# A change to a kernel

A Trainium2 kernel in Tile. Each change is traced through the code before it is run; then its result is given, and at the end why.

## The inputs

From the reference program:

~~~python
D_MODEL = 2048
BATCH = 1
SEQ = 256
DEPTH = 1
DEC_BATCH = 8
DEC_SEQ = 4
PAST_LEN = 2048
PAGE_SIZE = 128
POOL_WINDOWS = (2, 4, 8, 16)
N_POOL_GROUPS = len(POOL_WINDOWS)
POOL_GROUP = D_MODEL // 16
POOL_WIDTH = N_POOL_GROUPS * POOL_GROUP
POOL_BUF = max(POOL_WINDOWS) - 1
CONV_WIDTH = D_MODEL // 2
CONV_K = 3
CONV_BUF = CONV_K - 1
CHUNK = 128
N_SGU_GROUPS = 4
SGU_GROUP = D_MODEL // 16
SGU_WIDTH = N_SGU_GROUPS * SGU_GROUP
N_BRANCH = 3
D_FF = 4 * D_MODEL
N_MOD = 6
EPS = 1e-6
OFF_POOL = 0
OFF_CONV = OFF_POOL + POOL_WIDTH
OFF_SGU = OFF_CONV + 3 * CONV_WIDTH
OFF_GATE = OFF_SGU + 2 * SGU_WIDTH
N_IN = OFF_GATE + N_BRANCH * D_MODEL
kernel_name = "hybrid_pool_conv_sgu_decoder_step"
_drawn_inputs = setup_inputs
def setup_inputs(seed: int = 0) -> dict:
    key = jax.random.key(seed)
    ks = jax.random.split(key, 24)
    f32 = jnp.float32
    nrm = lambda k, shape, s: jax.random.normal(k, shape, f32) * s
    return {
        "x_prompt": nrm(ks[0], (BATCH, SEQ, D_MODEL), 1.0),
        "x_sample": nrm(ks[1], (DEC_BATCH, DEC_SEQ, D_MODEL), 1.0),
        "state_pool": nrm(ks[2], (DEPTH, DEC_BATCH, POOL_BUF, POOL_WIDTH), 1.0),
        "state_conv": nrm(ks[3], (DEPTH, DEC_BATCH, CONV_BUF, CONV_WIDTH), 1.0),
        "c_prompt": nrm(ks[4], (BATCH, D_MODEL), 1.0),
        "c_sample": nrm(ks[5], (DEC_BATCH, D_MODEL), 1.0),
        "norm1": 1.0 + nrm(ks[6], (DEPTH, D_MODEL), 0.05),
        "norm2": 1.0 + nrm(ks[7], (DEPTH, D_MODEL), 0.05),
        "w_ada": nrm(ks[8], (DEPTH, D_MODEL, N_MOD * D_MODEL), 0.5 * D_MODEL ** -0.5),
        "b_ada": nrm(ks[9], (DEPTH, N_MOD * D_MODEL), 0.02),
        "w_in": nrm(ks[10], (DEPTH, D_MODEL, N_IN), D_MODEL ** -0.5),
        "w_pool_grp": nrm(ks[11], (DEPTH, N_POOL_GROUPS, POOL_GROUP, POOL_GROUP), POOL_GROUP ** -0.5),
        "pool_scale": 1.0 + nrm(ks[12], (DEPTH, POOL_WIDTH), 0.1),
        "w_conv": nrm(ks[13], (DEPTH, CONV_K, CONV_WIDTH), CONV_K ** -0.5),
        "sgu_norm": 1.0 + nrm(ks[14], (DEPTH, SGU_WIDTH), 0.05),
        "w_sgu": nrm(ks[15], (DEPTH, N_SGU_GROUPS, CHUNK, CHUNK), CHUNK ** -0.5),
        "b_sgu": 1.0 + nrm(ks[16], (DEPTH, N_SGU_GROUPS, CHUNK), 0.1),
        "w_br_pool": nrm(ks[17], (DEPTH, POOL_WIDTH, D_MODEL), POOL_WIDTH ** -0.5),
        "w_br_conv": nrm(ks[18], (DEPTH, CONV_WIDTH, D_MODEL), CONV_WIDTH ** -0.5),
        "w_br_sgu": nrm(ks[19], (DEPTH, SGU_WIDTH, D_MODEL), SGU_WIDTH ** -0.5),
        "w_out": nrm(ks[20], (DEPTH, D_MODEL, D_MODEL), D_MODEL ** -0.5),
        "w_ff1": nrm(ks[21], (DEPTH, D_MODEL, D_FF), D_MODEL ** -0.5),
        "w_ff2": nrm(ks[22], (DEPTH, D_FF, D_MODEL), D_FF ** -0.5),
        "final_norm": 1.0 + nrm(ks[23], (D_MODEL,), 0.05),
    }
def setup_inputs(seed=0):
    import zlib
    import numpy as np
    out = dict(_drawn_inputs(seed))
    spreads = {}
    factors = {'pool_scale': 3.845, 'b_sgu': 4.886, 'norm2': 3.189}
    for name, (base, spread) in spreads.items():
        noise = np.random.default_rng([zlib.crc32(name.encode()), seed]).standard_normal(out[name].shape)
        drawn = base * np.exp(spread * noise) if base else spread * noise
        out[name] = __import__('jax').numpy.asarray(drawn.astype(out[name].dtype))
    for name, factor in factors.items():
        out[name] = (out[name] * factor).astype(out[name].dtype)
    return out
~~~

## The kernel

This version passes the check below. Parts that the changes do not touch are left out, as marked.

~~~python
from contextlib import ExitStack
import concourse.bass as bass
import concourse.tile as tile
from concourse import mybir
from concourse.masks import make_identity
from concourse._compat import with_exitstack
F32 = mybir.dt.float32
F32R = mybir.dt.float32r
AF = mybir.ActivationFunctionType
ALU = mybir.AluOpType
AX = mybir.AxisListType
P = 128
D = 2048
KT = D // P
TP = 256
NS = 8
TS = 4
T = TP + NS * TS
NSEQ = NS + 1
TU = T + NSEQ + 1
EPS = 1e-6
OFF_P, OFF_XC, OFF_BC, OFF_CC, OFF_U, OFF_V, OFF_G = 0, 512, 1536, 2560, 3584, 4096, 4608
SQRT_2_PI = 0.7978845608028654
RAW = 9
LOOK_SPLIT = 3
@with_exitstack
def decoder_step(ctx: ExitStack, tc: tile.TileContext, A: dict, O: dict):
    nc = tc.nc
    V, S, G, PE = nc.vector, nc.scalar, nc.gpsimd, nc.tensor
    const = ctx.enter_context(tc.tile_pool(name="const", bufs=1))
    rawp = ctx.enter_context(tc.tile_pool(name="rawp", bufs=RAW))
    whp = ctx.enter_context(tc.tile_pool(name="whp", bufs=4))
    wlp = ctx.enter_context(tc.tile_pool(name="wlp", bufs=4))
    actp = ctx.enter_context(tc.tile_pool(name="actp", bufs=16))
    gp = ctx.enter_context(tc.tile_pool(name="gp", bufs=11))
    sp = ctx.enter_context(tc.tile_pool(name="sp", bufs=2))
    psA = ctx.enter_context(tc.tile_pool(name="psA", bufs=6, space=bass.MemoryType.PSUM))
    psB = ctx.enter_context(tc.tile_pool(name="psB", bufs=2, space=bass.MemoryType.PSUM))
    def raw(shape=(P, 2, 512)):
        return rawp.tile(list(shape), F32, tag="raw", name="raw")
    def gtile(shape=(P, 4, T)):
        return gp.tile(list(shape), F32, tag="g", name="g")
    def atile(dt=F32R, shape=(P, 4, TU)):
        return actp.tile(list(shape), dt, tag="act", name="act")
    def bankA():
        return psA.tile([P, 512], F32, tag="acc", name="acc")
    def bankB():
        return psB.tile([P, 512], F32, tag="misc", name="misc")
# ... lines 49 to 64 left out
    NB = 44
# ... lines 66 to 69 left out
    ident = const.tile([P, P], F32, name="ident")
    make_identity(nc, ident)
    ones = const.tile([P, P], F32, name="ones")
    V.memset(ones, 1.0)
    th = cc[0:72, 1, :]
    S.activation(out=th, in_=c72, func=AF.Tanh, scale=0.5)
    V.scalar_tensor_tensor(out=th, in0=th, scalar=1.0, in1=c72, op0=ALU.add, op1=ALU.mult)
    V.tensor_scalar_mul(th, th, 0.5)
    cT = const.tile([P, KT, 32], F32, name="cT")
# ... lines 79 to 81 left out
        PE.transpose(out=cps[:, hf * 72:hf * 72 + 72], in_=th[:, hf * P:(hf + 1) * P], identity=ident[:72, :72])
    V.tensor_copy(out=cT.rearrange("p (i h) s -> p h i s", h=2)[:, :, :, 0:NSEQ],
                  in_=cps[:, 0:144].rearrange("p (h s i) -> p h i s", h=2, i=8))
    vT = const.tile([P, P + NB], F32, name="vT")
    def prep_vec():
        vps = bankB()
        PE.transpose(out=vps[:, 0:P], in_=vecA, identity=ident)
        PE.transpose(out=vps[:, P:P + NB], in_=vecB, identity=ident[:NB, :NB])
        V.tensor_copy(out=vT, in_=vps[:, 0:P + NB])
    bT, n1T, n2T = vT[:, 0:96], vT[:, 96:112], vT[:, 112:128]
    psT, wcT, fnT = vT[:, 128:132], vT[:, 132:156], vT[:, 156:172]
    H = [None] * 4
    st = {}
    mod = const.tile([P, 6, KT, NSEQ], F32, name="mod")
    def mod_rows(m, k0, n):
        dst = mod[:, m, k0:k0 + n, :]
        V.tensor_tensor(out=dst, in0=dst, in1=bT[:, m * 16 + k0:m * 16 + k0 + n].unsqueeze(2).broadcast_to([P, n, NSEQ]),
                        op=ALU.add)
        if m in (1, 4):
            nT = n1T if m == 1 else n2T
            V.scalar_tensor_tensor(out=dst, in0=dst, scalar=1.0,
                                   in1=nT[:, k0:k0 + n].unsqueeze(2).broadcast_to([P, n, NSEQ]),
                                   op0=ALU.add, op1=ALU.mult)
    class AdaFirst:
        early, fenced = False, -1
        def __init__(self, st, t0, nt, steps):
            self.st, self.t0, self.nt, self.steps = st, t0, nt, steps
            self.nk = 8 // nt
            self.nraw = 2 * len(steps)
        def load(self):
            self.w = {}
            for i in self.steps:
                for m in range(2):
                    w = raw((P, self.nk, self.nt * P))
                    c0 = m * D + self.t0 * P
                    r0 = i * self.nk * P
                    nc.sync.dma_start(out=w, in_=A["w_ada"][0, r0:r0 + self.nk * P, c0:c0 + self.nt * P]
                                      .rearrange("(t p) n -> p t n", p=P))
                    self.w[i, m] = w
        def split(self):
            pass
        def mm(self):
# ... lines 124 to 133 left out
            if (self.steps[-1] + 1) * self.nk == KT:
                with tc.high_priority():
                    ev = sp.tile([P, 512], F32, tag="ev", name="ev", bufs=1)
                    st["ev"] = S.copy(out=ev[:, 0:self.nt * P], in_=acc).ins
                    self.finish(ev)
            return []
        def finish(self, ev):
            t0, nt = self.t0, self.nt
            tp = bankB()
# ... lines 143 to 152 left out
    def ada_first(t0, nt, per=2):
        s_ = {}
        return [AdaFirst(s_, t0, nt, list(range(i, i + per))) for i in range(0, 2 * nt, per)]
    class Ada:
        early, fenced = False, -1
        def __init__(self, st, m, kts):
            self.st, self.m, self.kts = st, m, kts
            self.nraw = 2 * len(kts)
        def load(self):
            self.w = {}
            for kt in self.kts:
                for hf in range(2):
                    w = raw((P, 1024))
                    c0 = self.m * D + hf * 1024
                    nc.sync.dma_start(out=w, in_=A["w_ada"][0, kt * P:(kt + 1) * P, c0:c0 + 1024])
                    self.w[kt, hf] = w
        def split(self):
            pass
        def mm(self):
            if self.kts[0] == 0:
                self.st["acc"] = bankB()
            acc = self.st["acc"]
            for kt in self.kts:
                for j in range(4):
                    PE.matmul(out=acc[32 * j:32 * j + 32, :], lhsT=cT[:, kt, :],
                              rhs=self.w[kt, j // 2][:, (j % 2) * 512:(j % 2 + 1) * 512],
                              start=kt == 0, stop=kt == KT - 1)
            if self.kts[-1] == KT - 1:
                ev = sp.tile([P, 512], F32, tag="ev", name="ev", bufs=1)
                S.copy(out=ev, in_=acc)
                return [(2, lambda: self.finish(ev))]
            return []
        def finish(self, ev):
            tp = bankB()
            for b in range(4):
                PE.transpose(out=tp[:, b * P:(b + 1) * P], in_=ev[:, b * P:(b + 1) * P], identity=ident)
            m = self.m
            V.tensor_copy(out=mod[:, m, :, :].rearrange("p (q b) s -> p q b s", b=4),
                          in_=tp.rearrange("p (b q s) -> p q b s", b=4, q=4)[:, :, :, 0:NSEQ])
            mod_rows(m, 0, KT)
    class Piece:
        nraw, early, fenced = 1, True, -1
        def __init__(self, st, src, k0, n0, kts, rhs, first, last, done, width=T):
            self.st, self.src, self.k0, self.n0, self.width = st, src, k0, n0, width
            self.kts, self.rhs, self.first, self.last, self.done = kts, rhs, first, last, done
            self.later, self.before, self.block = False, [], None
            self.after_act = self.after_vec = None
        def load(self):
            self.w = raw()
            nc.sync.dma_start(out=self.w, in_=self.src[self.k0:self.k0 + 256, self.n0:self.n0 + 512]
                              .rearrange("(t p) n -> p t n", p=P))
        def split(self):
            self.wh = whp.tile([P, 2, 512], F32R, tag="wh", name="wh")
            self.wl = wlp.tile([P, 2, 512], F32R, tag="wl", name="wl")
            with ExitStack() as order:
                for after in (self.after_act, self.after_vec):
                    if after:
                        order.enter_context(tc.issue_after(st[after]))
                S.copy(out=self.wh, in_=self.w)
                V.tensor_sub(out=self.wl, in0=self.w, in1=self.wh.bitcast(F32))
        def products(self, b):
            acc = self.st["acc"][b][:, 0:self.width]
            bs = slice(b * P, (b + 1) * P)
            for i, kt in enumerate(self.kts):
                xh, xl = self.rhs(kt)
                f, l = self.first and i == 0, self.last and i == 1
                PE.matmul(out=acc, lhsT=self.wh[:, i, bs], rhs=xh, start=f, stop=False)
                PE.matmul(out=acc, lhsT=self.wh[:, i, bs], rhs=xl, start=False, stop=False)
                st["pe"] = PE.matmul(out=acc, lhsT=self.wl[:, i, bs], rhs=xh, start=False, stop=l).ins
        def mm(self):
            if self.first:
                self.st["acc"] = [bankA() for _ in range(4)]
            if self.later:
# ... lines 226 to 234 left out
    def group(src, n0, kts, rhs, done, krow0=0, width=T):
        st = {}
        np_ = len(kts) // 2
        return [Piece(st, src, krow0 + i * 256, n0, kts[2 * i:2 * i + 2], rhs, i == 0, i == np_ - 1, done, width)
                for i in range(np_)]
    def chunked(src, n0, rhs, done, chunks):
        part = {}
        last = len(chunks) - 1
        def gather(c):
            def fn(ps):
                if c == 0:
                    part["t"] = atile(F32, (P, 4, T))
                t = part["t"]
                for b in range(4):
                    if c == 0:
                        S.copy(out=t[:, b, :], in_=ps[b])
                    else:
                        V.tensor_add(out=t[:, b, :], in0=ps[b], in1=t[:, b, :])
                if c == last:
                    return done([t[:, b, :] for b in range(4)], t)
            return fn
        return [group(src, n0, list(range(t0, t0 + nt)), rhs, gather(c), krow0=t0 * P)
                for c, (t0, nt) in enumerate(chunks)]
    class Call:
        nraw, early, fenced = 0, False, -1
        def __init__(self, fn, load=None):
            self.fn, self.ld = fn, load
        def load(self):
            if self.ld:
                self.ld()
        def split(self):
            pass
        def mm(self):
            return self.fn() or []
    def drive(items):
        pend = []
        nl = ns = held = 0
        for i, it in enumerate(items):
            while ns < min(len(items), i + LOOK_SPLIT):
                if items[ns].fenced > i:
# ... lines 275 to 289 left out
            if not it.early:
                held -= it.nraw
            again = True
            for h in pend:
                h[0] -= 1
            while again:
                again = False
                for h in list(pend):
                    if h[0] <= 0:
                        pend.remove(h)
                        for n in h[1]() or []:
                            pend.append([n[0], n[1]])
                        again = True
        while pend:
            h = min(pend, key=lambda z: z[0])
            pend.remove(h)
            for n in h[1]() or []:
                pend.append([n[0] + h[0], n[1]])
    def split_into(hi, lo, src, scale=None):
        if scale is None:
            S.copy(out=hi, in_=src)
            V.tensor_sub(out=lo, in0=src, in1=hi.bitcast(F32))
        else:
            S.mul(out=hi, in_=src, mul=scale)
            V.scalar_tensor_tensor(out=lo, in0=src, scalar=scale, in1=hi.bitcast(F32),
                                   op0=ALU.mult, op1=ALU.subtract)
    def split_act(src, scale=None):
        hi, lo = atile(), atile()
        split_into(hi[:, :, 0:T], lo[:, :, 0:T], src, scale)
        return hi, lo
    def rstd_of(out, parts, n, name):
        v = sp.tile([P, out.shape[1]], F32, tag=name + "v", name=name + "v", bufs=1)
        t = sp.tile([P, out.shape[1]], F32, tag=name + "t", name=name + "t", bufs=1)
        V.memset(v, 1.0)
        for rows, c0, c1, src in parts:
            V.tensor_scalar(out=v[:rows, c0:c1], in0=src, scalar1=1.0 / n, scalar2=EPS, op0=ALU.mult, op1=ALU.add)
        S.activation(out=t, in_=v, func=AF.Sqrt)
        V.reciprocal(out=out, in_=t)
        V.scalar_tensor_tensor(out=t, in0=out, scalar=-0.5, in1=out, op0=ALU.mult, op1=ALU.mult)
        V.tensor_mul(out=t, in0=t, in1=v)
        V.scalar_tensor_tensor(out=out, in0=t, scalar=1.5, in1=out, op0=ALU.add, op1=ALU.mult)
    TILES = ((0, 128), (128, 128), (256, 32))
    def bcast_rstd(rstd, bank):
        ps = bank()
        for t_, (c0, n) in enumerate(TILES):
            dg = sp.tile([P, P], F32, tag="diag", name="diag")
            V.tensor_scalar_mul(dg[:n, :n], ident[:n, :n], rstd[:n, t_:t_ + 1])
            PE.matmul(out=ps[:, c0:c0 + n], lhsT=ones[:n, :], rhs=dg[:n, :n], start=True, stop=True)
        bc = sp.tile([P, T], F32, tag="rbc", name="rbc", bufs=1)
        S.copy(out=bc, in_=ps[:, 0:T])
        return bc
    def modulated(dst, x, bc, q, ms, mh, b0=0, n=4):
# ... lines 342 to 344 left out
        def per_seq(m):
            return mod[:, m, k0:k0 + n, 1:NSEQ].unsqueeze(3).broadcast_to([P, n, NS, TS])
        for b in range(n):
            V.scalar_tensor_tensor(out=t[:, b, 0:TP], in0=x[:, b, 0:TP], scalar=mod[:, ms, k0 + b, 0:1],
                                   in1=bc[:, 0:TP], op0=ALU.mult, op1=ALU.mult)
        ts_ = t[:, :, TP:T]
        V.tensor_tensor(out=ts_, in0=x[:, :, TP:T], in1=bc[:, TP:T].unsqueeze(1).broadcast_to([P, n, NS * TS]),
                        op=ALU.mult)
        t4 = ts_.rearrange("p b (n i) -> p b n i", i=TS)
        V.tensor_tensor(out=t4, in0=t4, in1=per_seq(ms), op=ALU.mult)
        V.tensor_tensor(out=t4, in0=t4, in1=per_seq(mh), op=ALU.add)
        for b in range(n):
            S.activation(out=hi[:, b, 0:TP], in_=t[:, b, 0:TP], func=AF.Identity, bias=mod[:, mh, k0 + b, 0:1])
        after_act = S.copy(out=hi[:, :, TP:T], in_=ts_)
        for b in range(n):
            V.scalar_tensor_tensor(out=lo[:, b, 0:TP], in0=t[:, b, 0:TP], scalar=mod[:, mh, k0 + b, 0:1],
                                   in1=hi[:, b, 0:TP].bitcast(F32), op0=ALU.add, op1=ALU.subtract)
        after_vec = V.tensor_sub(out=lo[:, :, TP:T], in0=ts_, in1=hi[:, :, TP:T].bitcast(F32))
        return after_act.ins, after_vec.ins
    def residual(x, q, b, ps, mg, eng=None):
        kt = 4 * q + b
        V.scalar_tensor_tensor(out=x[:, b, 0:TP], in0=ps[:, 0:TP], scalar=mod[:, mg, kt, 0:1],
                               in1=x[:, b, 0:TP], op0=ALU.mult, op1=ALU.add)
        t = sp.tile([P, NS * TS], F32, tag="rt", name="rt", bufs=2)
        V.tensor_tensor(out=t.rearrange("p (n i) -> p n i", i=TS), in0=ps[:, TP:T].rearrange("p (n i) -> p n i", i=TS),
                        in1=mod[:, mg, kt, 1:NSEQ].unsqueeze(2).broadcast_to([P, NS, TS]), op=ALU.mult)
        (eng or G).tensor_add(out=x[:, b, TP:T], in0=x[:, b, TP:T], in1=t)
    X = [gtile() for _ in range(4)]
    ssx = const.tile([P, 3, 2], F32, name="ssx")
    V.memset(ssx, 1.0)
    def x_squares(hf):
        junk = gtile((P, 1024))
        for tt, (halves, rows) in enumerate(xs):
            S.activation(out=junk[:rows], in_=halves[hf][:rows], func=AF.Square, accum_out=ssx[:rows, tt, hf:hf + 1])
    def x_blocks(b0, b1, move):
        for b in range(b0, b1):
            acc = bankA()
            for tt, (halves, rows) in enumerate(xs):
                st["pe"] = PE.transpose(out=acc[:, tt * P:tt * P + rows],
                                        in_=halves[b // 8][:rows, (b % 8) * P:(b % 8 + 1) * P],
                                        identity=ident[:rows, :rows]).ins
            move(out=X[b // 4][:, b % 4, :], in_=acc[:, 0:T])
    def x_stats():
        ss1 = const.tile([P, 3], F32, name="ss1")
        V.tensor_reduce(out=ss1, in_=ssx, axis=AX.X, op=ALU.add)
        r1 = const.tile([P, 3], F32, name="r1")
        rstd_of(r1, [(P, 0, 3, ss1)], D, "n1")
        st["bc1"] = bcast_rstd(r1, bankA)
    def rhs_of(parts, width=T):
        def rhs(kt):
            hi, lo = parts[kt // 4]
            return hi[:, kt % 4, 0:width], lo[:, kt % 4, 0:width]
        return rhs
    wgp = const.tile([P, 4, P], F32, name="wgp")
    sgn = const.tile([P, 512], F32, name="sgn")
    bsg = const.tile([P, 4, P], F32, name="bsg")
    sgT = const.tile([P, 4, P], F32, name="sgT")
    bd = const.tile([32, 4, 32], F32, name="bd")
    rc = const.tile([P, 15], F32, name="rc")
    spT = const.tile([P, 4, 120], F32, name="spT")
    scT = const.tile([P, 8, 16], F32, name="scT")
    def load_consts():
        wsg = st["wsg"] = gtile((P, 4, P))
        nc.sync.dma_start(out=wsg, in_=A["w_sgu"][0].rearrange("g i j -> i g j"))
        st["stp"] = gtile((P, 512))
        nc.sync.dma_start(out=st["stp"][0:120], in_=A["state_pool"][0].rearrange("n k f -> (n k) f"))
        st["stc"] = gtile((P, 1024))
        nc.sync.dma_start(out=st["stc"][0:16], in_=A["state_conv"][0].rearrange("n k f -> (n k) f"))
        nc.sync.dma_start(out=sgn, in_=A["sgu_norm"].broadcast_to([P, 512]))
        nc.sync.dma_start(out=wgp, in_=A["w_pool_grp"][0].rearrange("g c d -> c g d"))
        nc.sync.dma_start(out=bsg.rearrange("p g i -> p (g i)"),
                    in_=A["b_sgu"].rearrange("o g i -> o (g i)").broadcast_to([P, 512]))
    def mask_consts():
        wsg = st["wsg"]
        G.affine_select(out=wsg, in_=wsg, compare_op=ALU.is_ge, fill=0.0, base=0, pattern=[[0, 4], [-1, P]],
                        channel_multiplier=1)
        G.memset(bd, 0.0)
        for t_ in range(15):
            G.memset(rc[:, t_:t_ + 1], 1.0 / (t_ + 1))
        nc.sync.dma_start(out=O["new_pool_sample"][0, :, 0:11, :], in_=A["state_pool"][0, :, 4:15, :])
    def prep_sgu():
        tp = bankB()
        for g in range(4):
            PE.transpose(out=tp[:, g * P:(g + 1) * P], in_=st["wsg"][:, g, :], identity=ident)
        V.tensor_copy(out=sgT.rearrange("p g i -> p (g i)"), in_=tp)
        for n in range(NS):
            G.dma_start(out=bd[4 * n:4 * n + 4, :, 4 * n:4 * n + 4], in_=sgT[0:4, :, 0:4])
    def prep_states():
        stp, stc = st["stp"], st["stc"]
        tp = bankB()
        for g in range(4):
            PE.transpose(out=tp[:, g * 120:(g + 1) * 120], in_=stp[0:120, g * P:(g + 1) * P], identity=ident[:120, :120])
        V.tensor_copy(out=spT.rearrange("p g r -> p (g r)"), in_=tp[:, 0:480])
        tp = bankB()
        for b in range(8):
            PE.transpose(out=tp[:, b * 16:(b + 1) * 16], in_=stc[0:16, b * P:(b + 1) * P], identity=ident[:16, :16])
        V.tensor_copy(out=scT.rearrange("p g r -> p (g r)"), in_=tp[:, 0:128])
    rhs_h = rhs_of(H)
    w_in = A["w_in"][0]
    K16 = list(range(KT))
    BR = [None] * 4
    def gelu2(v):
        t = gtile()
        S.activation(out=t, in_=v, func=AF.Square)
        V.tensor_scalar(out=t, in0=t, scalar1=0.044715, scalar2=1.0, op0=ALU.mult, op1=ALU.add)
        V.tensor_mul(out=t, in0=t, in1=v)
        S.activation(out=t, in_=t, func=AF.Tanh, scale=SQRT_2_PI)
        V.scalar_tensor_tensor(out=v, in0=t, scalar=1.0, in1=v, op0=ALU.add, op1=ALU.mult)
        return v
    def done_v(ps, t):
        st["gv"] = gelu2(t)
        return [(6, v_norm)]
    def v_norm():
        ss = const.tile([P, 3], F32, name="ssv")
        V.memset(ss, 1.0)
        rv = const.tile([P, 3], F32, name="rv")
        st["vt"] = [gtile((P, 512)), gtile((P, 512)), gtile((P, 512))]
        junk = gtile((P, 512))
        for tt, (c0, n) in enumerate(TILES):
            tp = bankB()
            for b in range(4):
                PE.transpose(out=tp[:n, b * P:(b + 1) * P], in_=st["gv"][:, b, c0:c0 + n], identity=ident)
            vt = st["vt"][tt]
            V.tensor_copy(out=vt[:n], in_=tp[:n])
            S.activation(out=junk[:n], in_=vt[:n], func=AF.Square, scale=0.5, accum_out=ss[:n, tt:tt + 1])
        rstd_of(rv, [(P, 0, 3, ss)], 512, "nv")
        V.tensor_scalar_mul(rv, rv, 0.5)
        for tt, (c0, n) in enumerate(TILES):
            vt = st["vt"][tt]
            V.scalar_tensor_tensor(out=vt[:n], in0=vt[:n], scalar=rv[:n, tt:tt + 1], in1=sgn[:n],
                                   op0=ALU.mult, op1=ALU.mult)
        G.dma_start(out=O["new_v_prompt"][0, 0], in_=st["vt"][1])
        G.dma_start(out=O["new_v_sample"][0].rearrange("n t f -> (n t) f"), in_=st["vt"][2][0:32])
        return [(3, spatial)]
    def spatial():
        sg = gtile()
        st["sg"] = sg
        vt = st["vt"]
        for g in range(4):
            gs = slice(g * P, (g + 1) * P)
            ps = bankB()
            for k in range(2):
                PE.matmul(out=ps[:, k * P:(k + 1) * P], lhsT=vt[k][:, gs], rhs=sgT[:, g, :], start=True, stop=True)
            PE.matmul(out=ps[:, TP:T], lhsT=vt[2][0:32, gs], rhs=bd[:, g, :], start=True, stop=True)
            V.tensor_tensor(out=sg[:, g, 0:TP].rearrange("p (k i) -> p k i", k=2),
                            in0=ps[:, 0:TP].rearrange("p (k i) -> p k i", k=2),
                            in1=bsg[:, g, :].unsqueeze(1).broadcast_to([P, 2, P]), op=ALU.add)
            V.tensor_tensor(out=sg[:, g, TP:T].rearrange("p (n i) -> p n i", i=TS),
                            in0=ps[:, TP:T].rearrange("p (n i) -> p n i", i=TS),
                            in1=bsg[:, g, 0:TS].unsqueeze(1).broadcast_to([P, NS, TS]), op=ALU.add)
    def done_u(ps, t):
        gu = gelu2(t)
        V.scalar_tensor_tensor(out=gu, in0=gu, scalar=0.5, in1=st["sg"], op0=ALU.mult, op1=ALU.mult)
        BR[3] = split_act(gu)
    WP = 15 + TP + NS * 19
    def done_p(ps, _):
        fs, tail = [], gtile((P, 4, 47))
        for h in range(2):
            f = gtile((P, 2, WP))
            V.memset(f[:, :, 0:15], 0.0)
            for i in range(2):
                g = 2 * h + i
                S.copy(out=f[:, i, 15:15 + TP], in_=ps[g][:, 0:TP])
                fsam = f[:, i, 15 + TP:WP].rearrange("p (n k) -> p n k", k=19)
                S.copy(out=fsam[:, :, 15:19], in_=ps[g][:, TP:T].rearrange("p (n i) -> p n i", i=TS))
                S.copy(out=fsam[:, :, 0:15], in_=spT[:, g, :].rearrange("p (n k) -> p n k", k=15))
                S.copy(out=tail[:, g, 0:15], in_=ps[g][:, TP - 15:TP])
                S.copy(out=tail[:, g, 15:47], in_=ps[g][:, TP:T])
            fs.append(f)
        st["ptail"], st["pf"], st["pd"] = tail, fs, gtile()
        return [(n, lambda g=g: pool_block(g)) for g, n in enumerate((1, 2, 4, 6))] + [(9, pool_mm)]
    def pool_block(g):
        f, d = st["pf"][g // 2][:, g % 2, :], st["pd"]
        lad = gtile((P, 2, WP))
        cur, off = f, 0
        for s in range(g + 1):
            sh = 1 << s
            off += sh
            V.tensor_add(out=lad[:, s % 2, off:WP], in0=cur[:, off:WP], in1=cur[:, off - sh:WP - sh])
            cur = lad[:, s % 2, :]
        w = 2 << g
        V.scalar_tensor_tensor(out=d[:, g, 0:TP], in0=cur[:, 15:15 + TP], scalar=1.0 / w, in1=f[:, 15:15 + TP],
                               op0=ALU.mult, op1=ALU.subtract)
        m = sp.tile([P, 15], F32, tag="edge", name="edge")
        V.tensor_mul(out=m[:, 0:w - 1], in0=cur[:, 15:15 + w - 1], in1=rc[:, 0:w - 1])
        V.tensor_sub(out=d[:, g, 0:w - 1], in0=m[:, 0:w - 1], in1=f[:, 15:15 + w - 1])
        sv = cur[:, 15 + TP:WP].rearrange("p (n k) -> p n k", k=19)[:, :, 15:19]
        fv = f[:, 15 + TP:WP].rearrange("p (n k) -> p n k", k=19)[:, :, 15:19]
        V.scalar_tensor_tensor(out=d[:, g, TP:T].rearrange("p (n i) -> p n i", i=TS), in0=sv, scalar=1.0 / w,
                               in1=fv, op0=ALU.mult, op1=ALU.subtract)
    def pool_mm():
        y = gtile()
        for g in range(4):
            ps = bankB()
            PE.matmul(out=ps[:, 0:T], lhsT=wgp[:, g, :], rhs=st["pd"][:, g, :], start=True, stop=True)
            V.tensor_scalar_mul(y[:, g, :], ps[:, 0:T], psT[:, g:g + 1])
        BR[0] = split_act(y)
        tp = bankB()
        for g in range(4):
            PE.transpose(out=tp[0:47, g * P:(g + 1) * P], in_=st["ptail"][:, g, :], identity=ident)
        o = gtile((P, 512))
        S.copy(out=o[0:47], in_=tp[0:47])
        G.dma_start(out=O["new_pool_prompt"][0, 0], in_=o[0:15])
        for n in range(NS):
            G.dma_start(out=O["new_pool_sample"][0, n, 11:15, :], in_=o[15 + 4 * n:19 + 4 * n])
    WC = 2 + TP + NS * 6
    def done_xc(ps, t):
        st["xc"] = t
    def done_cc(h):
        def done(ps, _):
            z = gtile((P, 4, WC))
            zs = z[:, :, 2 + TP:WC].rearrange("p b (n k) -> p b n k", k=6)
            V.memset(z[:, :, 0:2], 0.0)
            for b in range(4):
                S.copy(out=zs[:, b, :, 0:2], in_=scT[:, 4 * h + b, :].rearrange("p (n k) -> p n k", k=2))
                V.tensor_mul(out=z[:, b, 2:2 + TP], in0=ps[b][:, 0:TP], in1=st["xc"][:, b, 0:TP])
                V.tensor_mul(out=zs[:, b, :, 2:6], in0=ps[b][:, TP:T].rearrange("p (n i) -> p n i", i=TS),
                             in1=st["xc"][:, b, TP:T].rearrange("p (n i) -> p n i", i=TS))
            zt = sp.tile([P, 4, 18], F32, tag="zt", name="zt", bufs=1)
            V.tensor_copy(out=zt[:, :, 0:2], in_=z[:, :, TP:TP + 2])
            V.tensor_copy(out=zt[:, :, 2:18].rearrange("p b (n k) -> p b n k", k=2), in_=zs[:, :, :, 4:6])
            st["cv", h] = gtile((P, 4, WC))
            steps = (0, 0, 1, 1) if h == 0 else (1, 2, 3, 4)
            return [(n, lambda b=b: conv_block(h, z, b)) for b, n in enumerate(steps)] + [(6, lambda: conv_tail(h, zt))]
        return done
    def conv_block(h, z, b):
        cv, L = st["cv", h][:, b, :], WC - 2
        wk = [wcT[:, k * 8 + 4 * h + b:k * 8 + 4 * h + b + 1] for k in range(3)]
        S.mul(out=cv[:, 0:L], in_=z[:, b, 0:L], mul=wk[0])
        for k in (1, 2):
            V.scalar_tensor_tensor(out=cv[:, 0:L], in0=z[:, b, k:k + L], scalar=wk[k], in1=cv[:, 0:L],
                                   op0=ALU.mult, op1=ALU.add)
    def conv_tail(h, zt):
        tp = bankB()
        for b in range(4):
            PE.transpose(out=tp[0:18, b * P:(b + 1) * P], in_=zt[:, b, :], identity=ident)
        o = gtile((P, 512))
        S.copy(out=o[0:18], in_=tp[0:18])
        hs = slice(h * 512, (h + 1) * 512)
        G.dma_start(out=O["new_conv_prompt"][0, 0, :, hs], in_=o[0:2])
        G.dma_start(out=O["new_conv_sample"][0, :, :, hs].rearrange("n k f -> (n k) f"), in_=o[2:18])
    def done_bc(h):
        def done(ps, _=None):
            cv = st["cv", h]
            cs = cv[:, :, TP:WC - 2 + 0].rearrange("p b (n k) -> p b n k", k=6)
            y = gtile()
            for b in range(4):
                V.tensor_mul(out=y[:, b, 0:TP], in0=ps[b][:, 0:TP], in1=cv[:, b, 0:TP])
                V.tensor_mul(out=y[:, b, TP:T].rearrange("p (n i) -> p n i", i=TS),
                             in0=ps[b][:, TP:T].rearrange("p (n i) -> p n i", i=TS), in1=cs[:, b, :, 2:6])
            BR[1 + h] = split_act(y)
        return done
    M = [None] * 4
    MH = [None] * 4
    def done_gate(ps):
        t = gtile()
        for b in range(4):
            S.activation(out=t[:, b, :], in_=ps[b], func=AF.Tanh, scale=0.5)
        st["gate"] = t
    def done_br(j, b3):
        def done(ps):
            t = st["gate"]
            if b3 == 0:
                M[j] = gtile()
            for b in range(4):
                dst = M[j] if b3 == 0 else t
                V.scalar_tensor_tensor(out=dst[:, b, :], in0=t[:, b, :], scalar=1.0, in1=ps[b],
                                       op0=ALU.add, op1=ALU.mult)
            if b3:
                G.tensor_add(out=M[j], in0=M[j], in1=t)
        return done
    def split_merged(q):
        MH[q] = split_act(M[q], 0.5)
    sq_acc = const.tile([P, T], F32, name="sq_acc")
    def add_squares(q):
        sq = gtile()
        S.activation(out=sq, in_=X[q], func=AF.Square)
        G.tensor_add(out=sq[:, 0:2, :], in0=sq[:, 0:2, :], in1=sq[:, 2:4, :])
        if q == 0:
            G.tensor_add(out=sq_acc, in0=sq[:, 0, :], in1=sq[:, 1, :])
        else:
            G.tensor_add(out=sq[:, 0, :], in0=sq[:, 0, :], in1=sq[:, 1, :])
            G.tensor_add(out=sq_acc, in0=sq_acc, in1=sq[:, 0, :])
    def done_out(q):
        def done(ps):
            for b in range(4):
                residual(X[q], q, b, ps[b], 2)
            scaled(q)
            add_squares(q)
        return done
    def sum_squares(name, more=None):
        ps = bankB()
        for t_, (c0, n) in enumerate(TILES):
            PE.matmul(out=ps[:n, t_:t_ + 1], lhsT=sq_acc[:, c0:c0 + n], rhs=ones[:, 0:1], start=True, stop=more is None)
            if more is not None:
                PE.matmul(out=ps[:n, t_:t_ + 1], lhsT=more[:, c0:c0 + n], rhs=ones[:, 0:1], start=False, stop=True)
        r = const.tile([P, 3], F32, name=name + "r")
        rstd_of(r, [(P, 0, 2, ps[:, 0:2]), (32, 2, 3, ps[0:32, 2:3])], D, name)
        return r
    H2 = [None] * 4
    U = [None] * 4
    def scaled(q):
        t = gtile((P, 4, TU))
        for b in range(4):
            V.tensor_scalar_mul(t[:, b, 0:TP], X[q][:, b, 0:TP], mod[:, 4, 4 * q + b, 0:1])
        V.tensor_tensor(out=t[:, :, TP:T].rearrange("p b (n i) -> p b n i", i=TS),
                        in0=X[q][:, :, TP:T].rearrange("p b (n i) -> p b n i", i=TS),
                        in1=mod[:, 4, 4 * q:4 * q + 4, 1:NSEQ].unsqueeze(3).broadcast_to([P, 4, NS, TS]), op=ALU.mult)
        G.tensor_copy(out=t[:, :, T:T + NSEQ], in_=mod[:, 3, 4 * q:4 * q + 4, :])
        G.memset(t[:, :, T + NSEQ:TU], 0.0)
        U[q] = (atile(), atile())
        split_into(U[q][0], U[q][1], t)
    def norm2_a():
        st["r2"] = sum_squares("n2")
    def norm2_b():
        st["bc2"] = bcast_rstd(st["r2"], bankB)
    def norm2_c(q):
        def fn():
            H2[q] = (atile(), atile())
            modulated(H2[q], X[q], st["bc2"], q, 4, 3)
        return fn
    F = [None] * 4
    R = [None] * 2
    def done_ff1(i):
        def done(ps):
            r = gtile()
            for b in range(4):
                S.activation(out=r[:, b, :], in_=ps[b], func=AF.Relu)
            V.tensor_mul(out=r, in0=r, in1=r)
            F[i] = split_act(r)
        return done
    def done_ff1_scaled(i):
        def done(ps):
            r = gtile()
            sh = sp.tile([P, 4, NSEQ], F32, tag="shc", name="shc", bufs=1)
            for b in range(4):
                V.tensor_mul(out=r[:, b, :], in0=ps[b][:, 0:T], in1=st["bc2"])
                V.tensor_copy(out=sh[:, b, :], in_=ps[b][:, T:T + NSEQ])
            rs = r[:, :, TP:T].rearrange("p b (n i) -> p b n i", i=TS)
            V.tensor_tensor(out=rs, in0=rs, in1=sh[:, :, 1:NSEQ].unsqueeze(3).broadcast_to([P, 4, NS, TS]), op=ALU.add)
            for b in range(4):
                S.activation(out=r[:, b, 0:TP], in_=r[:, b, 0:TP], func=AF.Relu, bias=sh[:, b, 0:1])
            S.activation(out=r[:, :, TP:T], in_=r[:, :, TP:T], func=AF.Relu)
            V.tensor_mul(out=r, in0=r, in1=r)
            R[i] = r
        return done
    def split_scaled():
        for i in range(2):
            F[i] = split_act(R[i])
    Y = [[None] * 2 for _ in range(3)]
    def done_ff2(q4, j):
        def done(ps):
# ... lines 697 to 704 left out
            def out_t():
                for t_, (c0, n) in enumerate(TILES):
                    tp = bankB()
                    for b in range(4):
                        PE.transpose(out=tp[:n, b * P:(b + 1) * P], in_=xf[:, b, c0:c0 + n], identity=ident)
                    if j % 2 == 0:
                        Y[t_][j // 2] = atile(F32, (P, 1024))
                    (V.tensor_copy if t_ % 2 else S.copy)(out=Y[t_][j // 2][:n, (j % 2) * 512:(j % 2 + 1) * 512],
                                                          in_=tp[:n])
            return [(3, out_t)]
        return done
    def last_group(pieces):
        o = {}
        def transposes(b):
            for t_, (c0, n) in enumerate(TILES):
                PE.transpose(out=o["tp"][t_][:n, b * P:(b + 1) * P], in_=o["xf"][:, b, c0:c0 + n], identity=ident)
        def block(b, ps):
            if b == 0:
                o["tp"] = [bankA(), bankA(), bankB()]
                o["xf"], o["sq"] = gtile(), gtile()
            else:
                transposes(b - 1)
            x = X[3][:, b, :]
            residual(X[3], 3, b, ps, 5, V if b == 3 else G)
            S.activation(out=o["sq"][:, b, :], in_=x, func=AF.Square)
            if b < 3:
                G.tensor_add(out=sq_acc, in0=sq_acc, in1=o["sq"][:, b, :])
                S.mul(out=o["xf"][:, b, :], in_=x, mul=fnT[:, 12 + b:13 + b])
            else:
                V.tensor_scalar_mul(o["xf"][:, b, :], x, fnT[:, 12 + b:13 + b])
        def done(ps):
            r = sum_squares("n3", o["sq"][:, 3, :])
            transposes(3)
            dst = (O["y_prompt"][0, 0:128, :], O["y_prompt"][0, 128:256, :],
                   O["y_sample"].rearrange("n t d -> (n t) d"))
            def store(t_, hf):
                nc.sync.dma_start(out=dst[t_][:, hf * 1024:(hf + 1) * 1024], in_=Y[t_][hf][:TILES[t_][1]])
            def scale(eng, t_, hf, c0=0, src=None):
                n = TILES[t_][1]
                y = Y[t_][hf][:n, c0:c0 + 512] if hf else Y[t_][hf][:n]
                eng.tensor_scalar_mul(y, y if src is None else src[:n], r[:n, t_:t_ + 1])
            class ActMul:
                @staticmethod
                def tensor_scalar_mul(out, in_, m):
                    S.mul(out=out, in_=in_, mul=m)
            scale(V, 0, 0)
            store(0, 0)
            scale(ActMul, 1, 0)
            store(1, 0)
            for e, t_ in ((V, 0), (ActMul, 1), (V, 2)):
                scale(e, t_, 1, 512, o["tp"][t_])
                scale(e, t_, 1)
                store(t_, 1)
            scale(V, 2, 0)
            store(2, 0)
        for p in pieces[4:7]:
            p.later = True
        pieces[7].before, pieces[7].block, pieces[7].done = pieces[4:7], block, done
        return pieces
    def interleave(main, extra, tail):
        out, n, done = [], len(main) - tail, 0
        for i, x in enumerate(main):
            while done < len(extra) and done * n <= i * len(extra):
                out.append(extra[done])
                done += 1
            out.append(x)
        return out + extra[done:]
    chunks = [(0, 2), (2, 2), (4, 2), (6, 2), (8, 4), (12, 4)]
    first = [(OFF_V, done_v), (OFF_XC, done_xc), (OFF_CC, done_cc(0)), (OFF_BC, done_bc(0)), (OFF_P, done_p),
             (OFF_U, done_u), (OFF_XC + 512, done_xc), (OFF_CC + 512, done_cc(1))]
    first = [chunked(w_in, n0, rhs_h, dn, chunks) for n0, dn in first]
    a0 = ada_first(*chunks[0], per=1)
    fill = []
    for m in (2, 3, 4, 5):
        s_ = {}
        fill += [Ada(s_, m, [kt, kt + 1]) for kt in range(0, KT, 2)]
    def queued(fn):
        def run():
            with tc.issue_after(st["pe"]):
                return fn()
        return run
    def x_early():
        x_squares(0)
        x_blocks(0, 7, V.tensor_copy)
        x_squares(1)
    for it in a0:
        it.mm = queued(it.mm)
    items = [Call(x_early), a0[0], Call(queued(lambda: x_blocks(7, 9, V.tensor_copy))), a0[1],
             Call(queued(prep_vec)), Call(x_stats), a0[2],
             Call(queued(lambda: x_blocks(9, 10, V.tensor_copy))), a0[3],
             Call(queued(lambda: x_blocks(10, 13, S.copy))), Call(queued(lambda: x_blocks(13, KT, V.tensor_copy)))]
    for c in range(len(chunks)):
        ps_ = [x for g_ in first for x in g_[c]]
        ex = ada_first(*chunks[c + 1]) if c + 1 < len(chunks) else fill[0:4]
        if c == 0:
            for it in ex:
                it.mm = queued(it.mm)
        mix = ps_[0:2] + ex[0:1] + ps_[2:5] + ex[1:2] + ps_[5:] if c == 0 else interleave(ps_, ex, 2)
        if c == 3:
            mix = mix[:4] + [Call(mask_consts, load_consts)] + mix[4:]
        if c == 4:
            mix = mix[:4] + [Call(prep_states)] + mix[4:8] + [Call(prep_sgu)] + mix[8:]
        items += mix
    main = []
    main += group(w_in, OFF_BC + 512, K16, rhs_h, done_bc(1))
    brw = (A["w_br_pool"][0], A["w_br_conv"][0], A["w_br_sgu"][0])
    brk = ([0, 1, 2, 3], list(range(4, 12)), list(range(12, 16)))
    rhs_br = rhs_of(BR)
    for j in range(4):
        for b3 in range(3):
            main += group(w_in, OFF_G + b3 * D + j * 512, K16, rhs_h, done_gate)
            if j == 3 and b3 == 2:
                main.append(Call(lambda: [split_merged(q) for q in range(3)] and None))
            main += group(brw[b3], j * 512, brk[b3], rhs_br, done_br(j, b3))
    main.append(Call(lambda: split_merged(3)))
    rhs_m = rhs_of(MH)
    for q in range(4):
# ... lines 822 to 834 left out
    for q4 in range(4):
# ... lines 836 to 838 left out
        for j in range(4):
            g_ = group(w2, j * 512, K16, rhs_f, done_ff2(q4, j), krow0=q4 * D)
            items += last_group(g_) if q4 == 3 and j == 3 else g_
    f = max(i for i, it in enumerate(items) if isinstance(it, AdaFirst) and it.t0 == 0)
    for n, it in enumerate([it for it in items if isinstance(it, Piece)][:3]):
        it.fenced, it.after_act, it.after_vec = f + 1, "mod_act" if n else "ev", "mod_vec"
    drive(items)
_INS = ["x_prompt", "x_sample", "state_pool", "state_conv", "c_prompt", "c_sample", "norm1", "norm2", "w_ada",
        "b_ada", "w_in", "w_pool_grp", "pool_scale", "w_conv", "sgu_norm", "w_sgu", "b_sgu", "w_br_pool",
        "w_br_conv", "w_br_sgu", "w_out", "w_ff1", "w_ff2", "final_norm"]
_OUTS = [("y_prompt", (1, 256, 2048)), ("y_sample", (8, 4, 2048)), ("new_pool_prompt", (1, 1, 15, 512)),
# ... lines 850 to 852 left out
def kernel(**inputs):
# ... lines 854 to 860 left out
    for name in _INS:
        a = _np.ascontiguousarray(inputs[name])
        arrays[f"in_{name}"] = a
        ins[name] = nc.dram_tensor(f"in_{name}", a.shape, _mybir.dt.from_np(a.dtype), kind="ExternalInput").ap()
    for name, shape in _OUTS:
        outs[name] = nc.dram_tensor(f"out_{name}", shape, _mybir.dt.float32, kind="ExternalOutput").ap()
# ... lines 867 to 871 left out
~~~

## The check

Each version is built for the chip and then run in the instruction-level simulator with its race detector on. The run must end, and the outputs must be finite and agree with the reference within bounds. A version can fail by a data race, a semaphore race, a deadlock, NaN or inf, wrong values, a read of memory that it has not written, or a refusal by the build. The simulator fills memory that was never written with NaN and refuses most reads of bytes that still belong to an earlier tile. Tile gives a tile its slot at its first write; tiles of one tag take their slots in the order in which the code first writes them, while other ready work may be reordered; a deadlock over slots is found when the kernel is built. The race detector takes semaphore waits and drains, with what follows from them, as order. Queue order serves between TensorE's matmuls and transposes, except in the row-tile case below; on another engine it does not order a compute instruction's write after an earlier compute instruction's read, whatever the distance. It also counts as data races, when nothing orders them, two engines on one PSUM bank and 32-partition quadrant, reads included; two matmuls from different row tiles of one tiling mode into one bank and quadrant; and two Pool instructions in which different Q7 cores both read or both write the same 16 partitions, the cores being counted from each operand's start partition. A wait on an engine's compute instruction covers its earlier compute instructions. Most reads of SBUF or PSUM bytes last written under another tensor's name are refused, padding included.

## Change 1, to the kernel above

~~~diff
--- before.py
+++ after.py
@@ -453,21 +453,22 @@
         return v
     def done_v(ps, t):
         st["gv"] = gelu2(t)
-        return [(6, v_norm)]
+        st["ssv"] = const.tile([P, 3], F32, name="ssv")
+        V.memset(st["ssv"], 1.0)
+        st["vt"] = [gtile((P, 512)), gtile((P, 512)), gtile((P, 512))]
+        return [(4 + tt, lambda tt=tt: v_tokens(tt)) for tt in range(3)] + [(7, v_norm)]
+    def v_tokens(tt):
+        c0, n = TILES[tt]
+        tp = bankB()
+        for b in range(4):
+            PE.transpose(out=tp[:n, b * P:(b + 1) * P], in_=st["gv"][:, b, c0:c0 + n], identity=ident)
+        vt = st["vt"][tt]
+        V.tensor_copy(out=vt[:n], in_=tp[:n])
+        junk = sp.tile([P, 512], F32, tag="ev", name="ev", bufs=1)
+        S.activation(out=junk[:n], in_=vt[:n], func=AF.Square, scale=0.5, accum_out=st["ssv"][:n, tt:tt + 1])
     def v_norm():
-        ss = const.tile([P, 3], F32, name="ssv")
-        V.memset(ss, 1.0)
         rv = const.tile([P, 3], F32, name="rv")
-        st["vt"] = [gtile((P, 512)), gtile((P, 512)), gtile((P, 512))]
-        junk = gtile((P, 512))
-        for tt, (c0, n) in enumerate(TILES):
-            tp = bankB()
-            for b in range(4):
-                PE.transpose(out=tp[:n, b * P:(b + 1) * P], in_=st["gv"][:, b, c0:c0 + n], identity=ident)
-            vt = st["vt"][tt]
-            V.tensor_copy(out=vt[:n], in_=tp[:n])
-            S.activation(out=junk[:n], in_=vt[:n], func=AF.Square, scale=0.5, accum_out=ss[:n, tt:tt + 1])
-        rstd_of(rv, [(P, 0, 3, ss)], 512, "nv")
+        rstd_of(rv, [(P, 0, 3, st["ssv"])], 512, "nv")
         V.tensor_scalar_mul(rv, rv, 0.5)
         for tt, (c0, n) in enumerate(TILES):
             vt = st["vt"][tt]
@@ -475,23 +476,21 @@
                                    op0=ALU.mult, op1=ALU.mult)
         G.dma_start(out=O["new_v_prompt"][0, 0], in_=st["vt"][1])
         G.dma_start(out=O["new_v_sample"][0].rearrange("n t f -> (n t) f"), in_=st["vt"][2][0:32])
-        return [(3, spatial)]
-    def spatial():
-        sg = gtile()
-        st["sg"] = sg
-        vt = st["vt"]
-        for g in range(4):
-            gs = slice(g * P, (g + 1) * P)
-            ps = bankB()
-            for k in range(2):
-                PE.matmul(out=ps[:, k * P:(k + 1) * P], lhsT=vt[k][:, gs], rhs=sgT[:, g, :], start=True, stop=True)
-            PE.matmul(out=ps[:, TP:T], lhsT=vt[2][0:32, gs], rhs=bd[:, g, :], start=True, stop=True)
-            V.tensor_tensor(out=sg[:, g, 0:TP].rearrange("p (k i) -> p k i", k=2),
-                            in0=ps[:, 0:TP].rearrange("p (k i) -> p k i", k=2),
-                            in1=bsg[:, g, :].unsqueeze(1).broadcast_to([P, 2, P]), op=ALU.add)
-            V.tensor_tensor(out=sg[:, g, TP:T].rearrange("p (n i) -> p n i", i=TS),
-                            in0=ps[:, TP:T].rearrange("p (n i) -> p n i", i=TS),
-                            in1=bsg[:, g, 0:TS].unsqueeze(1).broadcast_to([P, NS, TS]), op=ALU.add)
+        st["sg"] = gtile()
+        return [(2 + g, lambda g=g: spatial(g)) for g in range(4)]
+    def spatial(g):
+        sg, vt = st["sg"], st["vt"]
+        gs = slice(g * P, (g + 1) * P)
+        ps = bankB()
+        for k in range(2):
+            PE.matmul(out=ps[:, k * P:(k + 1) * P], lhsT=vt[k][:, gs], rhs=sgT[:, g, :], start=True, stop=True)
+        PE.matmul(out=ps[:, TP:T], lhsT=vt[2][0:32, gs], rhs=bd[:, g, :], start=True, stop=True)
+        V.tensor_tensor(out=sg[:, g, 0:TP].rearrange("p (k i) -> p k i", k=2),
+                        in0=ps[:, 0:TP].rearrange("p (k i) -> p k i", k=2),
+                        in1=bsg[:, g, :].unsqueeze(1).broadcast_to([P, 2, P]), op=ALU.add)
+        V.tensor_tensor(out=sg[:, g, TP:T].rearrange("p (n i) -> p n i", i=TS),
+                        in0=ps[:, TP:T].rearrange("p (n i) -> p n i", i=TS),
+                        in1=bsg[:, g, 0:TS].unsqueeze(1).broadcast_to([P, NS, TS]), op=ALU.add)
     def done_u(ps, t):
         gu = gelu2(t)
         V.scalar_tensor_tensor(out=gu, in0=gu, scalar=0.5, in1=st["sg"], op0=ALU.mult, op1=ALU.mult)
@@ -511,8 +510,9 @@
                 S.copy(out=tail[:, g, 0:15], in_=ps[g][:, TP - 15:TP])
                 S.copy(out=tail[:, g, 15:47], in_=ps[g][:, TP:T])
             fs.append(f)
-        st["ptail"], st["pf"], st["pd"] = tail, fs, gtile()
-        return [(n, lambda g=g: pool_block(g)) for g, n in enumerate((1, 2, 4, 6))] + [(9, pool_mm)]
+        st["ptail"], st["pf"], st["pd"], st["py"] = tail, fs, gtile(), gtile()
+        return ([(n, lambda g=g: pool_block(g)) for g, n in enumerate((1, 2, 4, 6))]
+                + [(7 + g, lambda g=g: pool_mm(g)) for g in range(4)] + [(11, pool_out)])
     def pool_block(g):
         f, d = st["pf"][g // 2][:, g % 2, :], st["pd"]
         lad = gtile((P, 2, WP))
@@ -532,13 +532,12 @@
         fv = f[:, 15 + TP:WP].rearrange("p (n k) -> p n k", k=19)[:, :, 15:19]
         V.scalar_tensor_tensor(out=d[:, g, TP:T].rearrange("p (n i) -> p n i", i=TS), in0=sv, scalar=1.0 / w,
                                in1=fv, op0=ALU.mult, op1=ALU.subtract)
-    def pool_mm():
-        y = gtile()
-        for g in range(4):
-            ps = bankB()
-            PE.matmul(out=ps[:, 0:T], lhsT=wgp[:, g, :], rhs=st["pd"][:, g, :], start=True, stop=True)
-            V.tensor_scalar_mul(y[:, g, :], ps[:, 0:T], psT[:, g:g + 1])
-        BR[0] = split_act(y)
+    def pool_mm(g):
+        ps = bankB()
+        PE.matmul(out=ps[:, 0:T], lhsT=wgp[:, g, :], rhs=st["pd"][:, g, :], start=True, stop=True)
+        V.tensor_scalar_mul(st["py"][:, g, :], ps[:, 0:T], psT[:, g:g + 1])
+    def pool_out():
+        BR[0] = split_act(st["py"])
         tp = bankB()
         for g in range(4):
             PE.transpose(out=tp[0:47, g * P:(g + 1) * P], in_=st["ptail"][:, g, :], identity=ident)
@@ -771,7 +770,7 @@
         return out + extra[done:]
     chunks = [(0, 2), (2, 2), (4, 2), (6, 2), (8, 4), (12, 4)]
     first = [(OFF_V, done_v), (OFF_XC, done_xc), (OFF_CC, done_cc(0)), (OFF_BC, done_bc(0)), (OFF_P, done_p),
-             (OFF_U, done_u), (OFF_XC + 512, done_xc), (OFF_CC + 512, done_cc(1))]
+             (OFF_XC + 512, done_xc), (OFF_CC + 512, done_cc(1)), (OFF_U, done_u)]
     first = [chunked(w_in, n0, rhs_h, dn, chunks) for n0, dn in first]
     a0 = ada_first(*chunks[0], per=1)
     fill = []
~~~

### Trace

1. The diff, hunk by hunk.
 - `done_v` / `v_tokens`: `ssv` memset and the three `vt` tiles (pool `gp`, tag "g") are created in `done_v`. Transposes are spread over offsets 4, 5, 6, each taking one `bankB`. `junk` moves from tag "g" to `sp` tag "ev", bufs=1.
 - `v_norm`: offset 6 becomes 7; it uses `st["ssv"]`.
 - `spatial`: split into four calls at offsets 2 to 5, one `bankB` each. `sg` is tag "g".
 - `done_p`: adds `st["py"]`. `pool_mm(g)` sits at 7 to 10 and `pool_out` at 11, against one call at 9.
 - `first`: `OFF_U` moves to the end.

2. Names and operands. Who writes `st["ssv"]` before its first read? `V.memset(st["ssv"], 1.0)` covers [P, 3], then `accum_out=st["ssv"][:n, tt:tt + 1]` fills rows n = 128, 128, 32. `rstd_of` reads all rows, and rows 32 to 127 of column 2 hold 1.0. `vt[2]` is written and read on 32 rows only. Operands, engines and memories match the removed code, so coverage holds.

3. Item order in the last chunk. `interleave(ps_, ex, 2)` has 16 pieces, 4 extras and n = 14. Extras go in when done*14 <= i*4: i = 0, 4, 7, 11. The sequence is 0 E0, 1 V0, 2 V1, 3 X0, 4 X1, 5 E1, 6 C0, 7 C1, 8 B0, 9 E2, 10 B1, 11 P0, 12 P1, 13 X'0, 14 E3, 15 X'1, 16 C'0, 17 C'1, 18 U0, 19 U1. Where `drive` appends an item's callbacks is in left-out lines. Two readings are therefore run: A, appended before the printed decrement (offset k runs after item i+k-1), and B, appended after it (i+k). Callbacks returned by a callback are appended in printed lines, after the decrement.

4. Does `junk` in tag "ev" collide with `Ada`'s `ev`, which stays live two items until `finish`? The extras here are `fill[0:4]`, m = 2 with kts 0 to 7. `if self.kts[-1] == KT - 1` is false for each, and the `AdaFirst` evacuations belong to earlier chunks. `v_tokens` runs after items 5 to 7 (A) or 6 to 8 (B). No `ev` is live there, so that slot is free.

5. Is `sg` complete before `done_u`? `v_norm` runs at item 8 (A) or 9 (B), and `spatial(0..3)` at 10 to 13 or 11 to 14. `done_u` is at 19. `st["xc"]` is rewritten at 15, after `done_cc(0)` at 7 used it, and is used again at 17. `BR[0]` is set at about 22 or 23. Its first reader comes after the eight `OFF_BC + 512` pieces and the eight gate pieces, so past item 35. The values are in order.

6. Act slots: bufs=16, `H` takes 8, the parts 8. `done_bc(0)` at item 10 needs 2 for `BR[1]`. Parts still live are P, U, X', C', and V's part is last read at `v_tokens(2)`, so 12 + 2 = 14. `BR[3]` and `BR[0]` come when most parts are gone. This tag fits.

7. Tag "g": bufs=11, so is the longer life of `vt` affordable? `X` holds 4 for the whole run. Counts in code order:
 - `X` and the three `vt` tiles alone: X 4 + vt 3 = 7. `done_cc(0)` at item 7 adds z and cv, giving 9; z goes after its `conv_block(3)`, leaving 8.
 - `done_bc(0)` at item 10: y makes 9; cv and y then go, leaving 7.
 - `spatial(0)` writes `sg` at item 10 (A) or 11 (B): 8.
 - `done_p` inside item 12 first-writes f0, tail and f1: 4 + 3 + 1 + 3 = 11. All slots are taken.
 - Next in that tag: `conv_tail(0)`, offset 6 from item 7, runs after item 12 (A) or 13 (B). Its `o = gtile((P, 512))` is first written by `S.copy(out=o[0:18], in_=tp[0:18])`. That is the twelfth tile.

8. Is any of the 11 released before `o` needs a slot? `vt` is read by `lhsT=vt[k][:, gs]` up to `spatial(3)`, at item 13 (A) or 14 (B), one item after `conv_tail` in either reading. `sg` waits for `done_u`, whose `gelu2` wants a "g" tile. f0 waits for `pool_block(1)` and f1 for `pool_block(3)`, each with a `lad` tile; tail waits for `pool_out`. Those tiles are all first written after `o`. Only `spatial(3)` could release anything ahead of `o`.

9. Can `spatial(2)` and `spatial(3)` be scheduled ahead while `o` waits? Each takes `ps = bankB()`, and `psB` has bufs=2. E0 ran `self.st["acc"] = bankB()` for m = 2, and that accumulator stays live until kt = 15, in `fill[7]`, outside this chunk. The other bank goes to `tp` in `conv_tail(0)`, whose only reader is the copy into `o`. In A, pend order puts `conv_tail` (appended at item 7) before `spatial(2)` (appended at 8). In B, `spatial(2)` shares item 13 with it and is likewise later in pend. So `tp` is first written before the banks of `spatial(2)` and `spatial(3)`. The ring is: copy into `o` needs a "g" slot; that slot needs `spatial(3)`; `spatial(3)` needs a bank; the bank needs the copy into `o`.

10. Could the `Ada` accumulator finish early and open the ring? `fill[4]` to `fill[7]` are placed by left-out lines. Work passing the block is limited: `done_cc(1)` needs a "g" tile, and `done_bc(1)` needs one while holding four of six `bankA` tiles. The following gate group wants four more and has two. Its splits then hold the four `wh` slots and the raw tiles queue behind them. The placement itself is unseen, but early completion is improbable.

11. Check of the count against the passing code. There `spatial` ran whole at item 10 or 11, so all three `vt` tiles were dead before item 12. The count at `done_p` was 4 + 1 + 3 = 8, and `o` made 9. The worst point of `v_norm` was X 4, z, vt 3, junk = 9, with cv 10. All are at most 11, so the counting agrees with bufs=11. Taking `junk` out of "g" saves one slot earlier, but nothing at item 12.

12. The pool split itself: `pool_mm(g)` at 7 to 10 follows `pool_block(3)` at 6, each with one bank evacuated at once. PSUM pairs are one writer then one reader on tracked tiles. No race appears there.

13. Weighing. Values, coverage, operands and the "ev" reuse close. The finding is twelve live tiles in an eleven-slot tag, with the release behind a PSUM bank held by the waiting copy. It holds under both readings of the unseen callback append; the remaining doubt is the left-out `drive` lines and the placement of later `Ada` items. The forecast is a slot deadlock reported at build.

Verdict before the run: it deadlocks (chance of passing: 12 in 100).

### Result

The version deadlocked.

~~~text
DeadlockException: Deadlock detected!
Tile misc_3148 (needed by I-3149, InstMatmult from kernel.py::486) is waiting for a slot of tag 'misc' (without tag= or offset=, a tile's tag is its name) of pool 'psB' (bufs=2); all of that tag's slots are held by misc_2584, misc_3139.
Tile g_3144 (needed by I-3145, InstTensorCopy from kernel.py::581) is waiting for a slot of tag 'g' (without tag= or offset=, a tile's tag is its name) of pool 'gp' (bufs=11); all of that tag's slots are held by g_122, g_123, g_124, g_125, g_2679, g_2680, g_2681, g_2944, g_3074, g_3075, g_3087.
Tile wh_3823 (needed by I-3825, InstTensorCopy from kernel.py::211) is waiting for a slot of tag 'wh' (without tag= or offset=, a tile's tag is its name) of pool 'whp' (bufs=4); all of that tag's slots are held by wh_3694, wh_3737, wh_3751, wh_3793.
Tile acc_3767 (needed by I-3781, InstMatmult from kernel.py::219) is waiting for a slot of tag 'acc' (without tag= or offset=, a tile's tag is its name) of pool 'psA' (bufs=6); all of that tag's slots are held by acc_3454, acc_3455, acc_3456, acc_3457, acc_3765, acc_3766.
Tile raw_3971 (needed by I-3972, InstDMACopy from kernel.py::202) is waiting for a slot of tag 'raw' (without tag= or offset=, a tile's tag is its name) of pool 'rawp' (bufs=9); all of that tag's slots are held by raw_3644, raw_3698, raw_3741, raw_3763, raw_3797, raw_3827, raw_3857, raw_3887, raw_3941.
If the tiles on a line above must be live at the same time, raise bufs= for their tag or give some of them another tag.
  line 866, in kernel: with _tile.TileContext(nc) as tc:
~~~

## Trying a fix

Steps 7 to 9 found it: `g_3144` is the `o` of `conv_tail(0)`; `misc_3139` is its `tp`, `misc_2584` likely the `Ada` accumulator. `misc_3148` is a late `spatial` bank, and the eleven `g` holders include `vt`. The repair must finish `spatial` before `done_p`.

~~~diff
--- before.py
+++ after.py
@@ -478,5 +478,5 @@
         G.dma_start(out=O["new_v_sample"][0].rearrange("n t f -> (n t) f"), in_=st["vt"][2][0:32])
         st["sg"] = gtile()
-        return [(2 + g, lambda g=g: spatial(g)) for g in range(4)]
+        return [(1 + g // 2, lambda g=g: spatial(g)) for g in range(4)]
     def spatial(g):
         sg, vt = st["sg"], st["vt"]
~~~

The four `spatial` calls now run after items 9 and 10, or 10 and 11, before `done_p` at 12. The three `vt` tiles are then dead, so `done_p` reaches 8 and `o` makes 9. The tightest later point is about 11: `py`, `z`, `cv` and the `gelu2` tile, or a `lad` beside `z` and `cv`. That fits 11 slots with no spare. The left-out `drive` lines and a hidden fault in the new order remain the risk. Chance of passing: 85 in 100.

The patched version passed the check.

The run confirms that the ring is gone; the patched version was not run on a chip, and the pass does not show which reading of `drive` holds. "The repair must finish `spatial` before `done_p`" is too strict: it need only end before `conv_tail(0)`, whose `tp` takes the bank. The patch cures the fault. It keeps four calls but runs them in pairs, giving up the spread over four items. A later offset for `conv_tail`, past `spatial(3)`, is another place to open the ring; it was not run.

## Why change 1 failed

The rule that decides is the one stated with the check: slots go by first write in code order within a tag. A tile that waits for a slot which only later code can free is stuck when that later code needs a slot of another tag, here a PSUM bank, which only the waiting instruction can release. Before the change the whole `spatial` ran in one callback at item 10 or 11, so every `vt` tile was dead before `done_p` wrote its tiles.

On a chip. The build stops while the instructions are being ordered, so no program exists and nothing reaches a chip.

The trace in hindsight. The forecast was right. Steps 7 to 9 decided it and hold: the count of the tag, the one possible release, and the bank that it needs.

Steps 3 and 10 leaned on left-out lines, the first on `drive`'s append point, the second on where `fill[4]` to `fill[7]` sit. The held bank bears out step 10, if it is the `Ada` accumulator: it does not finish early. The acc, wh and raw holders also match its account of what piles up behind.

Both readings of step 3 give this ring, but the message's ids favour B. Tiles and instructions share one count, `done_p` ends near id 3100, and the `tp` of `conv_tail(0)` comes almost forty ids later. That leaves room for `spatial(1)` and item 13's matmuls, where A would put `tp` directly after `done_p`. The patched version ends `spatial` before `done_p` in either reading, so its pass does not choose between them.

To carry over. When one callback is split over later items, list the tiles it keeps alive, count that tag at each first write up to its last part, and check whether the releasing part needs a slot of another tag, such as a PSUM bank, that only the waiting instruction can release.
